# A change to a kernel

A Trainium2 kernel in raw Bass. Each change is traced through the code before it is run; then its result is given, and at the end why.

## The inputs

From the reference program:

~~~python
D_MODEL = 1024
BATCH = 1
SEQ = 256
DEPTH = 2
DEC_BATCH = 8
DEC_SEQ = 1
PAST_LEN = 2048
PAGE_SIZE = 128
MIX_DIM = 2 * D_MODEL
RWKV_DIM = MIX_DIM // 2
RWKV_HEAD = 64
RWKV_HEADS = RWKV_DIM // RWKV_HEAD
DECAY_LORA = 64
AAA_LORA = 64
GATE_LORA = 160
RWKV_PROJ = 3 * RWKV_DIM + DECAY_LORA + AAA_LORA + GATE_LORA
RWKV_GN_EPS = 64e-5
SC_DIM = MIX_DIM // 4
SC_WIDTH = 3
SC_PROJ = 3 * SC_DIM
SSM_DIM = MIX_DIM // 4
SSM_HEADDIM = 64
SSM_HEADS = SSM_DIM // SSM_HEADDIM
SSM_GROUPS = 2
SSM_STATE = 128
SSM_CONV = 4
SSM_CONV_DIM = SSM_DIM + 2 * SSM_GROUPS * SSM_STATE
SSM_PROJ = SSM_DIM + SSM_CONV_DIM + SSM_HEADS
SSD_CHUNK = 128
IN_COLS = RWKV_PROJ + SC_PROJ + SSM_PROJ
D_FF = 2816
NORM_EPS = 1e-6
kernel_name = 'hymba_rwkv7_shortconv_mamba2_macaron_step'
~~~

The reference program's inputs, by name, type and shape:

~~~text
x_prompt: float32 [1, 256, 1024]
x_sample: float32 [8, 1, 1024]
state_rwkv_shift: float32 [2, 8, 3360]
state_rwkv_wkv: float32 [2, 8, 16, 64, 64]
state_sc_buf: float32 [2, 8, 2, 512]
state_ssm_conv: float32 [2, 8, 3, 1024]
state_ssm: float32 [2, 8, 8, 64, 128]
norm_ffn1: float32 [2, 1024]
ffn1_w_in: float32 [2, 1024, 5632]
ffn1_w_out: float32 [2, 2816, 1024]
norm_mix: float32 [2, 1024]
w_in: float32 [2, 1024, 6440]
rwkv_mu: float32 [2, 3360]
rwkv_w0: float32 [2, 1024]
rwkv_w2: float32 [2, 64, 1024]
rwkv_a0: float32 [2, 1024]
rwkv_a2: float32 [2, 64, 1024]
rwkv_g2: float32 [2, 160, 1024]
rwkv_k_k: float32 [2, 1024]
rwkv_k_a: float32 [2, 1024]
rwkv_r_k: float32 [2, 16, 64]
rwkv_ln_w: float32 [2, 1024]
rwkv_ln_b: float32 [2, 1024]
sc_conv_w: float32 [2, 3, 512]
sc_norm: float32 [2, 512]
ssm_conv_w: float32 [2, 4, 1024]
ssm_conv_b: float32 [2, 1024]
ssm_dt_bias: float32 [2, 8]
ssm_A_log: float32 [2, 8]
ssm_D: float32 [2, 8]
ssm_norm: float32 [2, 512]
w_out: float32 [2, 2048, 1024]
norm_ffn2: float32 [2, 1024]
ffn2_w_in: float32 [2, 1024, 5632]
ffn2_w_out: float32 [2, 2816, 1024]
norm_final: float32 [1024]
~~~

## The kernel

This version passes the check below. Parts that the changes do not touch are left out, as marked.

~~~python
from contextlib import ExitStack
import numpy as np
import concourse.bass as bass
from concourse import mybir
F32 = mybir.dt.float32
F32R = mybir.dt.float32r
ALU = mybir.AluOpType
ACT = mybir.ActivationFunctionType
AX = mybir.AxisListType
P = 128
D = 1024
T = 256
NS = 8
N = T + NS
DEPTH = 2
KT = D // P
FF = 2816
FT = FF // P
HS = 64
RT = 8
# ... lines 21 to 28 left out
C = 64
NCH = T // C
NORM_EPS = 1e-6
GN_EPS = 64e-5
DECAY = float(np.exp(-0.5))
LN_SCALE = 2.0 ** 20
LEVELS = (2, 4, 8, 16, 32)
ROWS_A = (("norm_ffn1", 8), ("norm_mix", 8), ("norm_ffn2", 8), ("rwkv_mu", 27), ("rwkv_w0", 8), ("rwkv_a0", 8),
          ("rwkv_k_k", 8), ("rwkv_k_a", 8), ("rwkv_r_k", 8), ("rwkv_ln_w", 8), ("rwkv_ln_b", 8))
ROWS_B = (("sc_conv_w", 12), ("sc_norm", 4), ("ssm_conv_w", 32), ("ssm_conv_b", 8), ("ssm_norm", 4))
# ... lines 39 to 45 left out
def shape_constants():
    i = np.arange(P)
    same = (i[:, None] // C) == (i[None, :] // C)
    parts = {}
    parts["ident"] = np.eye(P)
    parts["mean"] = np.full((P, P), 1.0 / D)
# ... lines 52 to 58 stand in the diff
    parts["levels"] = np.concatenate([level(b).T for b in LEVELS], 1) * 1.0
    t = np.arange(T)
    parts["neg"] = np.concatenate([np.where(t[None, :] >= i[:, None], 0.0, -1e30),
                                   np.where(i[None, :] >= i[:, None], 0.0, -1e30)], 1)
    one = np.zeros((P, 8, P))
    pair = np.zeros((P, 4, P))
# ... lines 65 to 69 left out
    parts["scan"] = np.tile((np.arange(C + 1) > 0) * 1.0, NCH)[None, :].repeat(P, 0)
# ... lines 71 to 85 left out
    def s(self, name):
        if name not in self.named:
            self.named[name] = self.sem(name)
        return self.named[name]
    def sb(self, name, shape, dt=F32):
        return self.ctx.enter_context(self.nc.sbuf_tensor(f"{self.tag}_{name}", shape, dt))
# ... lines 92 to 95 left out
                def _(pool):
                    for s in self.sems:
                        pool.sem_clear(s)
# ... lines 99 to 109 left out
        self.used = st.sem("half_used")
# ... lines 111 to 123 left out
        for (k, c0, w), src in self.pieces[p]:
# ... lines 125 to 131 left out
        p, _, w, k = self.halves[n]
# ... lines 133 to 139 left out
        _, _, w, k = self.halves[n]
# ... lines 141 to 144 left out
        _, _, w, k = self.halves[n]
# ... lines 146 to 153 left out
class Env:
    def const(self, name):
        at, n = CONST_WHERE[name]
        return self.cst[:, at:at + n]
# ... lines 158 to 204 left out
        for it in range(FT // 2):
# ... lines 206 to 226 left out
            def _(sp):
                for p in range(len(pieces)):
                    ws.load(sp, p)
            @block.gpsimd
            def _(pool):
                for n in range(0, OUT, 2):
                    ws.split_lo(pool, n)
# ... lines 234 to 308 left out
def load_stage(nc, env, d):
    with Stage(nc, "load") as st:
        xp = st.sb("x_rows", [P, 2, D])
        xs = st.sb("x_sample_rows", [NS, D])
        cst_in, rows_in, turned = st.sem("cst_in"), st.sem("rows_in"), st.sem("x_turned")
# ... lines 314 to 316 left out
            def _(sp):
                sp.dma_start(env.cst[:], d["cst"]).then_inc(cst_in, 16)
                sp.dma_start(xp[:], d["x_prompt"][0].rearrange("(a p) f -> p a f", p=P)).then_inc(rows_in, 16)
                sp.dma_start(xs[:], d["x_sample"].rearrange("b a f -> (b a) f")).then_inc(rows_in, 16)
            @block.gpsimd
            def _(pool):
                for i, v in enumerate((NORM_EPS, GN_EPS, 1.0)):
                    pool.memset(env.eps[:, i:i + 1], v).then_inc(eps_set, 1)
            @block.tensor
            def _(pe):
                pe.wait_ge(cst_in, 16)
                pe.wait_ge(rows_in, 32)
                for k in range(KT):
                    for a in range(2):
                        pe.transpose(env.ps[:, k, a * P:(a + 1) * P], xp[:, a, k * P:(k + 1) * P], env.const("ident"))
                    pe.transpose(env.ps[:, k, T:N], xs[:, k * P:(k + 1) * P],
                                 env.const("ident")[0:NS, 0:NS]).then_inc(turned, 1)
            @block.vector
            def _(dve):
                for k in range(KT):
                    dve.wait_ge(turned, k + 1)
                    dve.tensor_copy(env.x[:, k], env.ps[:, k, 0:N]).then_inc(copied, 1)
def vector_stage(nc, env, layer, d):
    with Stage(nc, "vec") as st:
        rows = st.sb("vector_rows", [P, 2, P])
# ... lines 342 to 345 left out
        turned, copied, derived = st.sem("rows_turned"), st.sem("cols_copied"), st.sem("cols_derived")
        a_done = st.sem("ssm_a_done")
        loads = []
        for which, group in ((0, ROWS_A), (1, ROWS_B)):
            for name, n in group:
                src = d[name][layer]
                at = COL[name] - which * P
                if name in ("rwkv_r_k", "sc_conv_w", "ssm_conv_w"):
                    src = src.rearrange("a b -> (a b)")
# ... lines 355 to 364 left out
        ps = env.ps
        nb = sum(n for _, n in ROWS_B)
        with nc.Block() as block:
            @block.gpsimd
            def _(pool):
                pool.memset(rows[:], 0.0).then_inc(zeroed, 1)
                pool.memset(shift[:, RWKV_PROJ:XT * P], 0.0).then_inc(zeroed, 1)
            @block.sync
            def _(sp):
                sp.wait_ge(zeroed, 2)
                for dst, src in loads[0::2]:
                    sp.dma_start(dst, src).then_inc(landed, 16)
            @block.scalar
            def _(act):
                act.wait_ge(zeroed, 2)
                for dst, src in loads[1::2]:
                    act.dma_start(dst, src).then_inc(landed, 16)
                act.wait_ge(landed, 16 * len(loads))
                act.activation(env.heads[:, 3:4], env.heads[:, 1:2], ACT.Exp).then_inc(a_done, 1)
            @block.tensor
            def _(pe):
                ident = env.const("ident")
# ... lines 387 to 400 left out
            def _(dve):
                dve.wait_ge(turned, 1)
                dve.tensor_copy(env.cols[:, 0:P + nb], ps[:, 0, 0:P + nb]).then_inc(copied, 1)
                dve.tensor_copy(env.shift[:], ps[:, 1, 0:XT * NS].rearrange("p (m b) -> p m b", b=NS)).then_inc(copied, 1)
                dve.tensor_copy(env.scb[:], ps[:, 2, 0:64].rearrange("p (m j) -> p m j", m=ST)).then_inc(copied, 1)
                dve.tensor_copy(env.conv[:], ps[:, 3, 0:192].rearrange("p (m j) -> p m j", m=8)).then_inc(copied, 1)
                dve.tensor_copy(env.dcol[:], ps[:, 4, 0:4]).then_inc(copied, 1)
                dve.wait_ge(copied, 5)
                dve.tensor_scalar(env.omu[:], env.col("rwkv_mu", 0, XT), -1.0, 1.0, ALU.mult, ALU.add).then_inc(derived, 1)
                dve.tensor_scalar(env.oka[:], env.col("rwkv_k_a", 0, RT), -1.0, 1.0, ALU.mult, ALU.add).then_inc(derived, 1)
                dve.wait_ge(a_done, 1)
                dve.tensor_scalar(env.heads[:, 4:5], env.heads[:, 3:4], -1.0, None, ALU.mult).then_inc(derived, 1)
def final_stage(nc, env, d):
    with Stage(nc, "fin") as st:
        sq, rt, rs = st.sb("fin_sq", [P, KT, N]), st.sb("fin_root", [P, N]), st.sb("fin_rs", [P, N])
        rows, gain = st.sb("gain_rows", [KT, P]), st.sb("gain_cols", [P, KT])
# ... lines 417 to 419 left out
        turned, copied, stored = st.sem("y_turned"), st.sem("y_copied"), st.sem("y_stored")
        ps = env.ps
        with nc.Block() as block:
            @block.sync
            def _(sp):
                sp.dma_start(rows[:], d["norm_final"].rearrange("(r f) -> r f", f=P)).then_inc(gain_in, 16)
                sp.wait_ge(copied, KT)
                sp.dma_start(d["y_prompt"][0].rearrange("(a p) f -> p a f", p=P), yp[:]).then_inc(stored, 16)
                sp.dma_start(d["y_sample"].rearrange("b a f -> (b a) f"), ys[:]).then_inc(stored, 16)
                sp.wait_ge(stored, 32)
            @block.scalar
            def _(act):
                act.activation(sq[:], env.x[:], ACT.Square).then_inc(squared, 1)
                act.wait_ge(summed, 1)
                act.activation(rt[:], ps[:, 6, 0:N], ACT.Sqrt, bias=env.eps[:, 0:1]).then_inc(rooted, 1)
            @block.tensor
            def _(pe):
                ident = env.const("ident")
# ... lines 438 to 466 left out
def projection_stage(nc, env, mix, layer, d):
    with Stage(nc, "proj") as st:
        w = d["w_in"][layer].rearrange("(k p) c -> p k c", p=P)
        pieces, halves, tiles = [], [], []
        def add(c0, widths, kinds):
# ... lines 472 to 479 left out
        for m in range(0, 24, 2):
            c0 = RWKV_PROJ + m * P
            kind = "sc" if m < 12 else ("z" if m < 16 else "xbc")
# ... lines 483 to 492 left out
        ps = env.ps
        with nc.Block() as block:
            @block.sync
            def _(sp):
                for p in range(len(pieces)):
                    ws.load(sp, p)
            @block.gpsimd
            def _(pool):
                pool.memset(prev[:, :, 0:1], 0.0).then_inc(zeroed, 1)
                pool.memset(mix.xs[:, XT - 1], 0.0).then_inc(zeroed, 1)
                pool.memset(mix.last[:, XT - 1], 0.0).then_inc(zeroed, 1)
                pool.memset(mix.xbc[:, :, 0:3], 0.0).then_inc(zeroed, 1)
                for n in range(0, H, 2):
                    ws.split_lo(pool, n)
            @block.scalar
            def _(act):
# ... lines 509 to 514 left out
                for n, (kind, m) in enumerate(tiles):
                    ws.split_hi(act, n + 4)
                    act.wait_ge(ws.used, n + 1)
                    bank, r = ps[:, n % 4, 0:N], halves[n][2]
                    if kind == "rwkv":
# ... lines 520 to 523 left out
                        act.activation(mix.xs[0:r, m], bank[0:r], ACT.Copy,
                                       scale=env.omu[0:r, m:m + 1]).then_inc(act_read, 1)
# ... lines 526 to 553 left out
            def _(pe):
                pe_mean(pe)
                pe_ready(pe)
                for n in range(H):
                    if n >= 4:
                        pe.wait_ge(act_read, n - 3)
                    ws.product(pe, n, ps[0:halves[n][2], n % 4, 0:N], h_hi, h_lo)
# ... lines 561 to 576 left out
def short_mixers_stage(nc, env, mix, layer, d):
    with Stage(nc, "ssm") as st:
        s, ps = st.s, env.ps
        ident, ones, mean = env.const("ident"), env.const("ones"), env.const("mean")
# ... lines 581 to 587 left out
        one_row, cum = st.sb("one_row", [8, T]), st.sb("cum", [8, T])
# ... lines 589 to 595 left out
        outer = st.sb("outer", [P, NS, P])
        diag = st.sb("diag", [P, NS, P])
# ... lines 598 to 605 left out
        with nc.Block() as block:
# ... lines 607 to 628 left out
            def _(pool):
                pool.memset(u[:, :, 0:2], 0.0).then_inc(s("u_zero"), 1)
                pool.memset(one_row[:], 1.0).then_inc(s("one_row"), 1)
                pool.wait_ge(s("spread_in"), 1)
                pool.wait_ge(s("state_in"), 64)
                for m in range(4):
                    dec = spread[:, m, 0:NS].unsqueeze(2).to_broadcast([P, NS, P])
                    pool.tensor_tensor(hst[:, m], hst[:, m], dec, ALU.mult).then_inc(s("hst_decayed"), 1)
            @block.scalar
            def _(act):
# ... lines 639 to 665 left out
                for g in range(2):
                    act.wait_ge(s("ssm_ms"), g + 1)
                    act.wait_ge(s("sc_inv"), 1)
                    act.activation(root[:, g], ps[:, 4 + g, 0:N], ACT.Sqrt, bias=env.eps[:, 0:1],
                                   scale=D / 256).then_inc(s("ssm_root"), 1)
# ... lines 671 to 674 left out
            def _(dve):
# ... lines 676 to 733 left out
                for v in range(4):
                    g, bc = v // 2, v % 2
# ... lines 736 to 818 left out
            def _(pe):
# ... lines 820 to 835 left out
                def row(h):
                    if h >= 2:
                        pe.wait_ge(s("row_read"), h - 1)
                        pe.wait_ge(s("seg_done"), 2 * (h - 1))
                    pe.matmul(ps[:, 7 if h % 2 else 0, 0:T], row8[0:8, h * P:(h + 1) * P], cum[:], start=True,
                              stop=True).then_inc(s("row_ps"), 1)
# ... lines 842 to 919 left out
            def _(sp):
                for p in range(len(pieces)):
                    ws.load(sp, p)
            @block.gpsimd
            def _(pool):
                for n in range(0, len(halves), 2):
                    ws.split_lo(pool, n)
            @block.scalar
            def _(act):
                for n in range(len(halves)):
                    ws.split_hi(act, n)
                    if n < 4:
                        act.activation(yr_hi[:, 2 * n:2 * n + 2], mix.xs[:, 2 * n:2 * n + 2], ACT.Copy).then_inc(y_hi_done, 1)
# ... lines 933 to 947 left out
            def _(pe):
                for n in range(len(halves)):
                    c, second, off = n // 4, n // 2 % 2, n % 2
                    mt = 2 * c + off
                    if mt >= 4 and not second:
                        pe.wait_ge(x_added, mt - 3)
                    if n == 2:
                        pe.wait_ge(y_hi_done, 4)
                        pe.wait_ge(y_lo_done, 4)
                    ws.product(pe, n, env.ps[:, mt % 4, 0:N], (mix.ys_hi, yr_hi)[second], (mix.ys_lo, yr_lo)[second],
                               start=not second, stop=second == 1)
# ... lines 959 to 961 left out
    mix = Mix()
# ... lines 963 to 965 left out
        mix.xs = make(ctx, "xs", [P, XT, N])
        mix.last = make(ctx, "last_rows", [P, XT, 9])
        mix.ys_hi = make(ctx, "y_short_hi", [P, MT - RT, N], F32R)
        mix.ys_lo = make(ctx, "y_short_lo", [P, MT - RT, N], F32R)
# ... lines 970 to 982 left out
        mix.kkn = make("kk_normed", [P, RT, N])
        mix.nb = make("minus_b", [P, RT, N])
        mix.cum = make("cum_decay", [P, RT, NCH, C + 1])
        mix.sws = make("decay_gate_sample", [P, RT, NS])
        mix.g = make("gate", [P, RT, N])
        mix.bonus = make("bonus", [P, RT, N])
# ... lines 989 to 991 left out
def rwkv_prepare(nc, env, mix, layer, d):
    with Stage(nc, "rprep") as st:
        s, ps = st.s, env.ps
# ... lines 995 to 1001 left out
        head = env.const("head")
        with nc.Block() as block:
            @block.sync
            def _(sp):
                sp.dma_start(wa2[0:64, :], d["rwkv_w2"][layer]).then_inc(s("lora_in"), 16)
                sp.dma_start(wa2[64:P, :], d["rwkv_a2"][layer]).then_inc(s("lora_in"), 16)
                sp.dma_start(g2[:], d["rwkv_g2"][layer][0:P]).then_inc(s("lora_in"), 16)
                sp.dma_start(g2b[:], d["rwkv_g2"][layer][P:160]).then_inc(s("lora_in"), 16)
            @block.gpsimd
            def _(pool):
                pool.memset(gates[:, :, :, 0:1], 0.0).then_inc(s("gates_zero"), 1)
                pool.memset(lnb[:], 0.5 * float(np.log(LN_SCALE))).then_inc(s("ln_bias"), 1)
# ... lines 1014 to 1038 left out
            def _(pe):
                pe.wait_ge(s("lora_in"), 64)
                pe.wait_ge(s("lr_done"), 3)
                for p in range(RT):
# ... lines 1043 to 1046 left out
                    pe.matmul(w_ps, wa2[0:64, c], mix.xs[0:64, 24], start=True, stop=True).then_inc(s("lora_ps"), 1)
                    pe.matmul(a_ps, wa2[64:P, c], mix.xs[64:P, 24], start=True, stop=True).then_inc(s("lora_ps"), 1)
                    pe.matmul(g_ps, g2[:, c], mix.xs[:, 25], start=True, stop=False)
                    pe.matmul(g_ps, g2b[:, c], mix.xs[0:32, 26], start=False, stop=True).then_inc(s("lora_ps"), 1)
                pe.wait_ge(s("kk_sq"), 1)
                for p in range(RT):
                    if p >= 2:
                        pe.wait_ge(s("norm_max"), p - 1)
                    pe.matmul(ps[:, 6 + p % 2, 0:N], head, sq[:, p], start=True, stop=True).then_inc(s("norm_ps"), 1)
                pe.wait_ge(s("norm_max"), RT)
                for p in range(RT):
# ... lines 1058 to 1060 left out
                    pe.matmul(ps[:, 6 + p % 2, 0:N], head, rk[:, p % 2], start=True, stop=True).then_inc(s("bonus_ps"), 1)
            @block.vector
            def _(dve):
# ... lines 1064 to 1069 left out
                for p in range(RT):
                    dve.tensor_tensor_scan(mix.cum[:, p].rearrange("p c t -> p (c t)"), env.const("scan"),
                                           gates[:, p].rearrange("p c t -> p (c t)"), 0.0, ALU.mult,
                                           ALU.add).then_inc(s("cum_done"), 1)
                dve.wait_ge(s("lora_read"), 3 * RT)
                for p in range(RT):
                    if p >= 2:
                        dve.wait_ge(s("k_done"), p - 1)
                    dve.tensor_scalar(fac[:, p % 2], mix.nb[:, p], env.col("rwkv_k_a", p), env.oka[:, p:p + 1],
                                      ALU.mult, ALU.add).then_inc(s("fac_done"), 1)
# ... lines 1080 to 1087 left out
                    if p:
                        dve.wait_ge(s("bonus_ps"), p)
                        dve.tensor_tensor(mix.bonus[:, p - 1], v[:, p - 1], ps[:, 6 + (p - 1) % 2, 0:N],
                                          ALU.mult).then_inc(s("bonus_done"), 1)
                dve.wait_ge(s("bonus_ps"), RT)
                dve.tensor_tensor(mix.bonus[:, RT - 1], v[:, RT - 1], ps[:, 6 + (RT - 1) % 2, 0:N],
                                  ALU.mult).then_inc(s("bonus_done"), 1)
                dve.wait_ge(s("norm_inv"), 1)
                dve.tensor_tensor(mix.kkn[:], mix.kkn[:], nrm[:], ALU.mult).then_inc(s("kkn_done"), 1)
                dve.wait_ge(s("kkn_done"), 1)
# ... lines 1098 to 1170 stand in the diff
                    act.activation(dst.rearrange("p a c f -> p (a c f)"), ps[:, TB, 0:w], ACT.Copy).then_inc(s("tok_in"), 1)
                def t1_copy(p, i):
                    n = LV * p + i
                    act.wait_ge(s("t1_ps"), n + 1)
                    if n:
                        act.wait_ge(s("ut_ps"), n)
                    act.activation(t1[:].rearrange("p q t -> p (q t)"), ps[:, T1B, :], ACT.Copy).then_inc(s("t1_in"), 1)
                def x_copy(p):
                    act.wait_ge(s("x_ps"), p + 1)
                    act.activation(x[:, p % 2].rearrange("p q t -> p (q t)"), ps[:, T1B, :], ACT.Copy).then_inc(s("x_in"), 1)
                def rhs_copy(p, c):
                    w, n = half[c % 2], 4 * p + c
                    act.wait_ge(s("rhs_ps"), n + 1)
                    act.activation(rhs[w], ps[w, SB, 0:P], ACT.Copy).then_inc(s("rhs_in"), 1)
                def sa_copy(p, c):
                    w, n = half[c % 2], 4 * p + c
                    act.wait_ge(s("sa_ps"), n + 1)
                    act.activation(sa[w, p % 2, c // 2], ps[w, TB, 0:P], ACT.Copy).then_inc(s("sa_in"), 1)
                def state_copy(p, c):
# ... lines 1190 to 1192 left out
                    if p and c == 0:
                        act.wait_ge(s("fin_ps"), p)
# ... lines 1195 to 1207 stand in the diff
                        if 0 <= l < RT and i:
                            t1_copy(l, i)
                        if c >= 0 and i:
                            state_copy(c, i - 1)
                        if c >= 0 and i < NCH:
# ... lines 1213 to 1215 left out
                        if g < RT and i == LV - 1:
                            tokens(g, 0)
                            tokens(g, 1)
                        if c >= 0 and i < NCH:
                            sa_copy(c, i)
                        if i == 1 and g + 1 < RT:
                            decays(g + 1)
                    if c >= 0:
# ... lines 1224 to 1229 stand in the diff
                    dve.wait_ge(s("g_ps"), 4 * p + j + 1)
                    if p >= 3 and j == 0:
                        dve.wait_ge(s("y_ps"), p - 2)
                    dve.tensor_tensor(gm[:, p % 3, j].rearrange("p (a k) t -> p a (k t)", a=2),
                                      ps[:, GB + j % 2, :].rearrange("p (a t) -> p a t", a=2),
                                      cau[:].unsqueeze(1).to_broadcast([P, 2, 2 * P]), ALU.mult).then_inc(s("masked"), 1)
                def start(p):
                    dve.wait_ge(s("first_done"), p + 1)
                    dve.tensor_tensor(xt[:, p % 3], xt[:, p % 3], ident.unsqueeze(1).to_broadcast([P, 4, P]),
                                      ALU.add).then_inc(s("start"), 1)
                def update(p, i):
                    four = lambda b: ps[:, b, :].rearrange("p (q t) -> p q t", q=4)
                    if i < LV - 1:
                        dve.wait_ge(s("u_ps"), (LV - 1) * p + i + 1)
                        if i:
                            dve.wait_ge(s("x_up"), (LV - 1) * p + i)
                        else:
                            dve.wait_ge(s("x_in"), p + 1)
                        dve.tensor_tensor(x[:, p % 2], x[:, p % 2], four(UB), ALU.add).then_inc(s("x_up"), 1)
                    dve.wait_ge(s("ut_ps"), LV * p + i + 1)
# ... lines 1250 to 1255 stand in the diff
                        if g < RT and i < 4:
# ... lines 1257 to 1262 stand in the diff
                        dve.wait_ge(s("y_ps"), c + 1)
                        dve.tensor_copy(r[:, c, 0:T], ps[:, YB, 0:T]).then_inc(s("y_in"), 1)
            @block.tensor
            def _(pe):
                def turn(p, part):
                    if part:
# ... lines 1269 to 1275 stand in the diff
                            mm = pe.transpose(ps[:, TB, at:at + P], x0[:, cp * P:(cp + 1) * P], ident)
                    mm.then_inc(s("tok_ps"), 1)
                def gram(p, j):
                    h, cp, bank = half[j // 2], j % 2, GB + j % 2
                    c, n = slice(cp * P, cp * P + P), 4 * p + j
                    if n >= 2:
# ... lines 1282 to 1289 stand in the diff
                    if p:
                        pe.wait_ge(s("t1_in"), LV * p)
                    for q in range(4):
                        mm = pe.transpose(ps[:, T1B, q * P:(q + 1) * P], xt[:, p % 3, q], ident)
                    mm.then_inc(s("x_ps"), 1)
                def level_t1(p, i):
                    n = LV * p + i
                    pe.wait_ge(s("lev_done"), n + 1)
                    if i:
                        pe.wait_ge(s("x_up"), (LV - 1) * p + i)
                        pe.wait_ge(s("t1_in"), n)
# ... lines 1301 to 1307 stand in the diff
                    pe.wait_ge(s("t1_in"), n + 1)
                    if n:
                        pe.wait_ge(s("xt_up"), n)
                    if i < LV - 1:
                        for q in range(4):
                            mm = pe.matmul(ps[:, UB, q * P:(q + 1) * P], xt[:, p % 3, q], t1[:, q], start=True, stop=True)
# ... lines 1314 to 1317 left out
                def chunk_rhs(p, c):
                    cp, w, n = c // 2, half[c % 2], 4 * p + c
                    if c == 0:
                        pe.wait_ge(s("xt_up"), LV * (p + 1))
                        pe.wait_ge(s("tok_in"), 2 * p + 2)
                        if p:
                            pe.wait_ge(s("fin_in"), 2 * p)
                    else:
                        pe.wait_ge(s("st_in"), 2 * n)
# ... lines 1327 to 1344 left out
                def chunk_sa(p, c):
# ... lines 1346 to 1354 left out
                    mm.then_inc(s("sa_ps"), 1)
                def chunk_state(p, c):
# ... lines 1357 to 1359 left out
                    pe.matmul(ps[:, SB, 0:P], tok[w, p % 3, 1, cp], tok[w, p % 3, 2, cp], start=c == 0, stop=False)
                    pe.wait_ge(s("sa_in"), n + 1)
                    pe.matmul(ps[:, SB, 0:P], tok[w, p % 3, 0, cp], sa[w, p % 2, cp], start=False,
                              stop=True).then_inc(s("st_ps"), 1)
                    if c % 2:
                        for h in range(2):
                            f = half[h]
                            mm = pe.matmul(ps[f, YB, cp * P:cp * P + P], sa[:, p % 2, cp, f], gm[:, p % 3, 2 * h + cp, 1],
# ... lines 1368 to 1373 stand in the diff
                        if 0 <= l < RT and i:
                            level_t1(l, i)
# ... lines 1376 to 1379 left out
                        if c >= 0 and i < NCH:
# ... lines 1381 to 1389 left out
                        if g < RT and i == LV - 1:
                            turn(g, 1)
                    if c >= 0:
                        pe.wait_ge(s("st_in"), 8 * (c + 1))
                        pe.transpose(ps[:, SB, 0:P], s0[:], ident).then_inc(s("fin_ps"), 1)
                    if g < RT:
                        turn_x(g)
# ... lines 1397 to 1426 stand in the diff
                    act.wait_ge(s("var_ps"), m + 1)
                    act.activation(sq[:, m], ps[:, m % 4, 0:N], ACT.Ln, bias=env.eps[:, 1:2], scale=1.0 / HS).then_inc(s("var_ln"), 1)
                act.wait_ge(s("var_ln"), RT)
# ... lines 1430 to 1444 stand in the diff
                pe.wait_ge(s("dev_sq"), 1)
                for m in range(RT):
                    if m >= 4:
                        pe.wait_ge(s("var_ln"), m - 3)
# ... lines 1449 to 1504 stand in the diff
                                             op0=ALU.mult, op1=ALU.add).then_inc(s("dev_done"), 1)
                dve.wait_ge(s("rstd"), 1)
                dve.tensor_tensor(dev[:], dev[:], sq[:], ALU.mult).then_inc(s("normed"), 1)
                dve.wait_ge(s("normed"), 1)
                for m in range(RT):
# ... lines 1510 to 1516 stand in the diff
    "y_prompt": (1, T, D), "y_sample": (NS, 1, D),
    "p_shift": (DEPTH, 1, RWKV_PROJ), "p_wkv": (DEPTH, 1, 16, HS, HS), "p_sc": (DEPTH, 1, 2, SC),
    "p_conv": (DEPTH, 1, 3, D), "p_ssm": (DEPTH, 1, 8, HS, P),
    "s_shift": (DEPTH, NS, RWKV_PROJ), "s_wkv": (DEPTH, NS, 16, HS, HS), "s_sc": (DEPTH, NS, 2, SC),
    "s_conv": (DEPTH, NS, 3, D), "s_ssm": (DEPTH, NS, 8, HS, P),
}
def trunk(nc, d, stages=("ffn1", "mix", "ffn2")):
    with ExitStack() as ctx:
        def sb(name, shape, dt=F32):
            return ctx.enter_context(nc.sbuf_tensor(name, shape, dt))
        env = Env()
        env.cst = sb("cst", [P, sum(n for _, n in CONST_WHERE.values())])
        env.x = sb("x", [P, KT, N])
        env.eps = sb("eps", [P, 3])
        env.cols = sb("cols", [P, NCOLS])
        env.omu = sb("one_minus_mu", [P, XT])
        env.oka = sb("one_minus_ka", [P, RT])
        env.shift = sb("shift_state", [P, XT, NS])
        env.scb = sb("sc_state", [P, ST, 2 * NS])
        env.conv = sb("conv_state", [P, 8, 3 * NS])
# ... lines 1537 to 1542 stand in the diff
            if "ffn1" in stages:
                ffn_stage(nc, env, layer, "ffn1", "norm_ffn1", d["ffn1_w_in"], d["ffn1_w_out"])
# ... lines 1545 to 1566 left out
~~~

## The check

Each version is built for the chip and then run in the instruction-level simulator with its race detector on. The run must end, and the outputs must be finite and agree with the reference within bounds. A version can fail by a data race, a semaphore race, a deadlock, NaN or inf, wrong values, a read of memory that it has not written, or a refusal by the build. The simulator fills memory that was never written with NaN and refuses most reads of bytes that still belong to an earlier tile.

## Change 1, to the kernel above

~~~diff
--- before.py
+++ after.py
@@ -52,7 +52,6 @@
     parts["ones"] = np.ones((P, P))
     parts["head"] = same * 1.0
     parts["cau2"] = np.concatenate([same & (i[:, None] < i[None, :]), same & (i[:, None] <= i[None, :])], 1) * 1.0
-    parts["eye64"] = np.concatenate([np.eye(C), np.eye(C)], 0)
     def level(b):
         return ((i[:, None] // (2 * b)) == (i[None, :] // (2 * b))) & (i[:, None] % (2 * b) >= b) & (i[None, :] % (2 * b) < b)
     parts["first"] = level(1).T * 1.0
@@ -1098,73 +1097,131 @@
                 dve.scalar_tensor_tensor(out=mix.nb[:], in0=mix.kkn[:], scalar=-1.0, in1=mix.nb[:], op0=ALU.mult,
                                          op1=ALU.mult).then_inc(s("nb_done"), 1)
 def rwkv_pairs(nc, env, mix, layer, d):
-    LV = len(LEVELS)
+    LV, V = len(LEVELS), 5
+    KK, DEC, MB, KEY, REC = range(V)
     with Stage(nc, "pair") as st:
         s, ps = st.s, env.ps
-        pq = st.sb("decays", [P, 4, 2, NCH, C + 1])
+        pq = st.sb("decays", [P, 2, 2, NCH, C + 1])
         ar = st.sb("a_r", [P, 4, 2, T])
-        bk = st.sb("b_k", [P, 4, 2, T])
+        bk = st.sb("b_k", [P, 2, 2, T])
+        cend = st.sb("chunk_decay", [P, RT, NCH])
         tok = st.sb("tok", [P, 3, 3, 2, P])
         gm = st.sb("products", [P, 3, 4, 4, P])
-        lev = st.sb("n_levels", [P, LV, 4, P])
+        lev = st.sb("n_levels", [P, 2, 4, P])
         x = st.sb("inverse", [P, 2, 4, P])
         xt = st.sb("inverse_t", [P, 3, 4, P])
         t1 = st.sb("n_x", [P, 4, P])
         rhs = st.sb("rhs", [P, P])
         sa = st.sb("sa", [P, 2, 2, P])
         s0 = st.sb("state", [P, P])
-        fin = st.sb("final_state", [P, RT, C])
+        fin = st.sb("final_state", [P, 2, C])
+        vecs = st.sb("sample_vecs", [P, RT, V, NS])
+        rows = st.sb("sample_rows", [P, V, NS, HS])
+        state = st.sb("sample_wkv", [P, 2, NS, HS])
+        prod, outer = st.sb("prod", [P, NS, HS]), st.sb("outer", [P, 2, NS, HS])
+        sav = st.sb("sample_sa", [P, NS])
         r, k, v = mix.xs[:, 0:8], mix.xs[:, 8:16], mix.xs[:, 16:24]
         ident, cau = env.const("ident"), env.const("cau2")
         first, levels = env.const("first"), env.const("levels")
         half = (slice(0, C), slice(C, P))
+        sin = d["state_rwkv_wkv"][layer].rearrange("b (m h) i j -> m (h i) b j", h=2)
+        sout = d["s_wkv"][layer].rearrange("b (m h) i j -> m (h i) b j", h=2)
+        fout = d["p_wkv"][layer, 0].rearrange("(m h) i j -> m (h i) j", h=2)
+        STEPS = 8
+        def load_row(e, m, n):
+            for h in range(2):
+                e.dma_start(rows[half[h], n].rearrange("p b j -> p (b j)"),
+                            d["row_scratch"][n, 2 * m + h].rearrange("b j -> (b j)").unsqueeze(0).to_broadcast([C, NS * HS])
+                            ).then_inc(s(f"row{n}_in"), 16)
         T1B, UB, GB, YB, TB, SB = 0, 1, 3, 5, 6, 7
         with nc.Block() as block:
             @block.sync
             def _(sp):
-                sp.wait_ge(s("fin_in"), 2 * RT)
-                sp.dma_start(d["p_wkv"][layer, 0].rearrange("(m h) i j -> (h i) m j", h=2), fin[:]).then_inc(s("stored"), 16)
-                sp.wait_ge(s("stored"), 16)
+                row_mem = d["row_scratch"]
+                sp.wait_ge(s("turned"), 2)
+                flat = rows[:].rearrange("p v b j -> p (v b j)")
+                for n in range(V):
+                    sp.dma_start(row_mem[n].rearrange("f b j -> b f j"),
+                                 flat[n * NS:(n + 1) * NS, 0:D].rearrange("b (f j) -> b f j", j=HS)).then_inc(s("scratch"), 16)
+                sp.wait_ge(s("scratch"), 16 * V)
+                for n in range(V):
+                    load_row(sp, 0, n)
+                for m in range(2):
+                    sp.dma_start(state[:, m], sin[m]).then_inc(s(f"state{m}_in"), 16)
+                for m in range(RT):
+                    for n, used in ((KK, 1), (DEC, 3), (MB, 4), (KEY, 0), (REC, 7)):
+                        if n == KEY:
+                            sp.wait_ge(s("key_row_used"), m + 1)
+                        else:
+                            sp.wait_ge(s("step"), STEPS * m + used)
+                        if m + 1 < RT:
+                            load_row(sp, m + 1, n)
+                        if n == KEY:
+                            sp.wait_ge(s("step"), STEPS * m + 6)
+                            sp.dma_start(sout[m], state[:, m % 2]).then_inc(s("stored"), 16)
+                    if m + 2 < RT:
+                        sp.wait_ge(s("stored"), 16 * (m + 1))
+                        sp.dma_start(state[:, m % 2], sin[m + 2]).then_inc(s(f"state{m % 2}_in"), 16)
+                sp.wait_ge(s("stored"), 16 * RT)
             @block.gpsimd
             def _(pool):
+                pool.tensor_copy(vecs[:, :, KK], mix.kkn[:, :, T:N]).then_inc(s("vecs"), 1)
+                pool.tensor_copy(vecs[:, :, MB], mix.nb[:, :, T:N]).then_inc(s("vecs"), 1)
+                pool.tensor_copy(vecs[:, :, KEY], k[:, :, T:N]).then_inc(s("vecs"), 1)
+                pool.tensor_copy(vecs[:, :, REC], r[:, :, T:N]).then_inc(s("vecs"), 1)
                 def weigh(p):
                     b4 = p % 4
                     pool.wait_ge(s("pq_done"), 2 * p + 2)
                     if p >= 4:
                         pool.wait_ge(s("y_ps"), p - 3)
+                    if p >= 2:
+                        pool.wait_ge(s("tok_ps"), 2 * (p - 1))
                     c4 = lambda a: a.rearrange("p (c t) -> p c t", c=NCH)
-                    dec, inv = pq[:, b4, 0], pq[:, b4, 1, :, 1:C + 1]
+                    dec, inv = pq[:, p % 2, 0], pq[:, p % 2, 1, :, 1:C + 1]
                     for out, x0, x1 in ((ar[:, b4, 0], mix.kkn[:, p, 0:T], dec[:, :, 0:C]),
-                                        (bk[:, b4, 0], mix.nb[:, p, 0:T], inv),
+                                        (bk[:, p % 2, 0], mix.nb[:, p, 0:T], inv),
                                         (ar[:, b4, 1], r[:, p, 0:T], dec[:, :, 1:C + 1]),
-                                        (bk[:, b4, 1], k[:, p, 0:T], inv)):
+                                        (bk[:, p % 2, 1], k[:, p, 0:T], inv)):
                         pool.tensor_tensor(c4(out), c4(x0), x1, ALU.mult).then_inc(s("weighed"), 1)
                 pool.memset(s0[:], 0.0).then_inc(s("zeroed"), 1)
+                def level(p, i):
+                    n = LV * p + i
+                    if n >= 2:
+                        pool.wait_ge(s("t1_ps"), n - 1)
+                    pool.tensor_tensor(lev[:, n % 2], gm[:, p % 3, :, 0],
+                                       levels[:, i * P:(i + 1) * P].unsqueeze(1).to_broadcast([P, 4, P]),
+                                       ALU.mult).then_inc(s("lev_done"), 1)
+                def key_row(m):
+                    pool.wait_ge(s(f"row{KEY}_in"), 32 * (m + 1))
+                    if m:
+                        pool.wait_ge(s("step"), STEPS * (m - 1) + 6)
+                    pool.tensor_tensor(outer[:, 1], rows[:, KEY], v[:, m, T:N].unsqueeze(2).to_broadcast([P, NS, HS]),
+                                       ALU.mult).then_inc(s("key_row_used"), 1)
                 weigh(0)
-                for p in range(RT):
-                    if p + 1 < RT:
-                        weigh(p + 1)
-                    pool.wait_ge(s("masked"), 4 * p + 4)
-                    nt = gm[:, p % 3, :, 0]
-                    def level(i):
-                        if p:
-                            pool.wait_ge(s("t1_ps"), LV * (p - 1) + i + 1)
-                        pool.tensor_tensor(lev[:, i], nt, levels[:, i * P:(i + 1) * P].unsqueeze(1).to_broadcast([P, 4, P]),
-                                           ALU.mult).then_inc(s("lev_done"), 1)
-                    if p >= 3:
-                        pool.wait_ge(s("sa_ps"), 4 * (p - 2))
-                    pool.tensor_tensor(xt[:, p % 3], nt, first[:].unsqueeze(1).to_broadcast([P, 4, P]),
-                                       ALU.mult).then_inc(s("first_done"), 1)
-                    for i in range(LV):
-                        level(i)
+                for g in range(RT + 1):
+                    l = g - 1
+                    if l >= 0:
+                        level(l, 1)
+                    if g + 1 < RT:
+                        weigh(g + 1)
+                    if l >= 0:
+                        key_row(l)
+                        for i in range(2, LV):
+                            level(l, i)
+                    if g < RT:
+                        pool.wait_ge(s("masked"), 4 * g + 4)
+                        if g >= 3:
+                            pool.wait_ge(s("sa_ps"), 4 * (g - 2))
+                        pool.tensor_tensor(xt[:, g % 3], gm[:, g % 3, :, 0], first[:].unsqueeze(1).to_broadcast([P, 4, P]),
+                                           ALU.mult).then_inc(s("first_done"), 1)
+                        level(g, 0)
             @block.scalar
             def _(act):
                 def decays(p):
-                    if p >= 4:
-                        act.wait_ge(s("st_in"), 8 * (p - 3))
-                        act.wait_ge(s("weighed"), 4 * (p - 3))
+                    if p >= 2:
+                        act.wait_ge(s("weighed"), 4 * (p - 1))
                     for i, sign in enumerate((-DECAY, DECAY)):
-                        act.activation(pq[:, p % 4, i], mix.cum[:, p], ACT.Exp, scale=sign).then_inc(s("pq_done"), 1)
+                        act.activation(pq[:, p % 2, i], mix.cum[:, p], ACT.Exp, scale=sign).then_inc(s("pq_done"), 1)
                 def tokens(p, part):
                     act.wait_ge(s("tok_ps"), 2 * p + part + 1)
                     dst, w = (tok[:, p % 3, 0:2], 512) if part == 0 else (tok[:, p % 3, 2:3], T)
@@ -1195,13 +1252,24 @@
                     for h in range(2):
                         q = half[h]
                         act.activation(s0[q, q], ps[q, SB, q], ACT.Copy,
-                                       scale=pq[q, p % 4, 0, c, C:C + 1]).then_inc(s("st_in"), 1)
+                                       scale=cend[q, p, c:c + 1]).then_inc(s("st_in"), 1)
                 def final_copy(p):
                     act.wait_ge(s("fin_ps"), p + 1)
+                    if p >= 2:
+                        act.wait_ge(s(f"fin{p % 2}_stored"), 16 * (p // 2))
                     for h in range(2):
                         q = half[h]
-                        act.activation(fin[q, p], ps[q, SB, q], ACT.Copy).then_inc(s("fin_in"), 1)
+                        act.activation(fin[q, p % 2], ps[q, SB, q], ACT.Copy).then_inc(s("fin_in"), 1)
+                    act.wait_ge(s("fin_in"), 2 * p + 2)
+                    act.dma_start(fout[p], fin[:, p % 2]).then_inc(s(f"fin{p % 2}_stored"), 16)
                 decays(0)
+                act.activation(vecs[:, :, DEC], mix.sws[:], ACT.Exp, scale=-DECAY).then_inc(s("vecs"), 1)
+                act.activation(cend[:], mix.cum[:, :, :, C], ACT.Exp, scale=-DECAY).then_inc(s("cend"), 1)
+                act.wait_ge(s("vecs_ps"), 1)
+                for i in range(2):
+                    act.activation(rows[0:V * NS].rearrange("p v b j -> p (v b j)")[:, i * 512:(i + 1) * 512],
+                                   ps[0:V * NS, UB + i, :], ACT.Copy).then_inc(s("turned"), 1)
+                act.wait_ge(s("cend"), 1)
                 for g in range(RT + 2):
                     l, c = g - 1, g - 2
                     for i in range(LV):
@@ -1224,6 +1292,8 @@
                         final_copy(c)
                     if g < RT:
                         x_copy(g)
+                for i in range(2):
+                    act.wait_ge(s(f"fin{i}_stored"), 16 * (RT // 2))
             @block.vector
             def _(dve):
                 def mask(p, j):
@@ -1250,6 +1320,34 @@
                     if i:
                         dve.wait_ge(s("xt_up"), LV * p + i)
                     dve.tensor_tensor(xt[:, p % 3], xt[:, p % 3], four(UB + 1), ALU.add).then_inc(s("xt_up"), 1)
+                wide = lambda a: a.unsqueeze(2).to_broadcast([P, NS, HS])
+                def step(m, i):
+                    st0, n = state[:, m % 2], STEPS * m + i
+                    if n:
+                        dve.wait_ge(s("step"), n)
+                    if i == 0:
+                        dve.wait_ge(s(f"state{m % 2}_in"), 16 * (m // 2 + 1))
+                        dve.wait_ge(s(f"row{KK}_in"), 32 * (m + 1))
+                        op = dve.tensor_tensor(prod[:], st0, rows[:, KK], ALU.mult)
+                    elif i == 1:
+                        op = dve.tensor_reduce(sav[:], prod[:], AX.X, ALU.add)
+                    elif i == 2:
+                        dve.wait_ge(s(f"row{DEC}_in"), 32 * (m + 1))
+                        op = dve.tensor_tensor(st0, st0, rows[:, DEC], ALU.mult)
+                    elif i == 3:
+                        dve.wait_ge(s(f"row{MB}_in"), 32 * (m + 1))
+                        op = dve.tensor_tensor(outer[:, 0], rows[:, MB], wide(sav[:]), ALU.mult)
+                    elif i == 4:
+                        op = dve.tensor_tensor(st0, st0, outer[:, 0], ALU.add)
+                    elif i == 5:
+                        dve.wait_ge(s("key_row_used"), m + 1)
+                        op = dve.tensor_tensor(st0, st0, outer[:, 1], ALU.add)
+                    elif i == 6:
+                        dve.wait_ge(s(f"row{REC}_in"), 32 * (m + 1))
+                        op = dve.tensor_tensor(prod[:], st0, rows[:, REC], ALU.mult)
+                    else:
+                        op = dve.tensor_reduce(r[:, m, T:N], prod[:], AX.X, ALU.add)
+                    op.then_inc(s("step"), 1)
                 for g in range(RT + 2):
                     l, c = g - 1, g - 2
                     for i in range(LV):
@@ -1257,6 +1355,9 @@
                             mask(g, i)
                         if 0 <= l < RT:
                             update(l, i)
+                            if i:
+                                step(l, 2 * i - 2)
+                                step(l, 2 * i - 1)
                     if g < RT:
                         start(g)
                     if c >= 0:
@@ -1269,7 +1370,7 @@
                         pe.wait_ge(s("tok_in"), 2 * p + 1)
                     elif p >= 2:
                         pe.wait_ge(s("sa_in"), 4 * (p - 1))
-                    src = [bk[:, p % 4, 0], bk[:, p % 4, 1]] if part == 0 else [v[:, p]]
+                    src = [bk[:, p % 2, 0], bk[:, p % 2, 1]] if part == 0 else [v[:, p]]
                     for i, x0 in enumerate(src):
                         for cp in range(2):
                             at = (2 * i + cp) * P
@@ -1282,8 +1383,8 @@
                         pe.wait_ge(s("masked"), n - 1)
                     if j == 0:
                         pe.wait_ge(s("weighed"), 4 * p + 4)
-                    pe.matmul(ps[:, bank, 0:T], bk[h, p % 4, 0, c], ar[h, p % 4, :, c], start=True, stop=True)
-                    pe.matmul(ps[:, bank, T:2 * T], bk[h, p % 4, 1, c], ar[h, p % 4, :, c], start=True,
+                    pe.matmul(ps[:, bank, 0:T], bk[h, p % 2, 0, c], ar[h, p % 4, :, c], start=True, stop=True)
+                    pe.matmul(ps[:, bank, T:2 * T], bk[h, p % 2, 1, c], ar[h, p % 4, :, c], start=True,
                               stop=True).then_inc(s("g_ps"), 1)
                 def turn_x(p):
                     pe.wait_ge(s("start"), p + 1)
@@ -1301,7 +1402,7 @@
                     else:
                         pe.wait_ge(s("x_in"), p + 1)
                     for q in range(4):
-                        mm = pe.matmul(ps[:, T1B, q * P:(q + 1) * P], lev[:, i, q], x[:, p % 2, q], start=True, stop=True)
+                        mm = pe.matmul(ps[:, T1B, q * P:(q + 1) * P], lev[:, n % 2, q], x[:, p % 2, q], start=True, stop=True)
                     mm.then_inc(s("t1_ps"), 1)
                 def level_u(p, i):
                     n = LV * p + i
@@ -1368,6 +1469,12 @@
                                            start=False, stop=c == 3, skip_group_check=True)
                         if c == 3:
                             mm.then_inc(s("y_ps"), 1)
+                pe.wait_ge(s("vecs"), V)
+                for m in range(RT):
+                    mm = pe.transpose(ps[0:V * NS, UB + m // 4, m % 4 * P:m % 4 * P + P],
+                                      vecs[:, m].rearrange("p v b -> p (v b)"), ident)
+                mm.then_inc(s("vecs_ps"), 1)
+                pe.wait_ge(s("turned"), 2)
                 for g in range(RT + 2):
                     l, c = g - 1, g - 2
                     for i in range(LV):
@@ -1397,30 +1504,11 @@
 def rwkv_finish(nc, env, mix, layer, d):
     with Stage(nc, "rfin") as st:
         s, ps = st.s, env.ps
-        state = st.sb("sample_wkv", [P, RT, NS, HS])
-        eye = st.sb("eye64", [P, HS])
-        diag = st.sb("diag", [P, 2, NS, HS])
-        prod, outer = st.sb("prod", [P, NS, HS]), st.sb("outer", [P, NS, HS])
-        sav = st.sb("sample_sa", [P, RT, NS])
-        wdec = st.sb("sample_decay", [P, RT, NS])
         dev, sq = st.sb("deviation", [P, RT, N]), st.sb("dev_sq", [P, RT, N])
-        y, k, v = mix.xs[:, 0:8], mix.xs[:, 8:16], mix.xs[:, 16:24]
-        ident, head = env.const("ident"), env.const("head")
-        sin = d["state_rwkv_wkv"][layer].rearrange("b (m h) i j -> m (h i) b j", h=2)
-        sout = d["s_wkv"][layer].rearrange("b (m h) i j -> m (h i) b j", h=2)
-        V = 5
+        y, head = mix.xs[:, 0:8], env.const("head")
         with nc.Block() as block:
-            @block.sync
-            def _(sp):
-                for m in range(RT):
-                    sp.dma_start(state[:, m], sin[m]).then_inc(s("state_in"), 16)
-                for m in range(RT):
-                    sp.wait_ge(s("state_new"), m + 1)
-                    sp.dma_start(sout[m], state[:, m]).then_inc(s("stored"), 16)
-                sp.wait_ge(s("stored"), 16 * RT)
             @block.scalar
             def _(act):
-                act.activation(wdec[:], mix.sws[:], ACT.Exp, scale=-DECAY).then_inc(s("wdec_done"), 1)
                 act.wait_ge(s("dev_done"), RT)
                 act.activation(sq[:], dev[:], ACT.Square).then_inc(s("dev_sq"), 1)
                 for m in range(RT):
@@ -1430,15 +1518,7 @@
                 act.activation(sq[:], sq[:], ACT.Exp, scale=-0.5).then_inc(s("rstd"), 1)
             @block.tensor
             def _(pe):
-                for n in range(RT * V):
-                    pe.wait_ge(s("diag_done"), n + 1)
-                    if n >= 4:
-                        pe.wait_ge(s("row_used"), n - 3)
-                    pe.matmul(ps[:, n % 4, :], head, diag[:, n % 2].rearrange("p b j -> p (b j)"), start=True,
-                              stop=True).then_inc(s("row_ps"), 1)
-                pe.wait_ge(s("row_used"), RT * V)
                 for m in range(RT):
-                    pe.wait_ge(s("y_ready"), 1)
                     if m >= 4:
                         pe.wait_ge(s("dev_done"), m - 3)
                     pe.matmul(ps[:, 4 + m % 4, 0:N], head, y[:, m], start=True, stop=True).then_inc(s("mean_ps"), 1)
@@ -1449,56 +1529,6 @@
                     pe.matmul(ps[:, m % 4, 0:N], head, sq[:, m], start=True, stop=True).then_inc(s("var_ps"), 1)
             @block.vector
             def _(dve):
-                dve.tensor_tensor(eye[:], ident[:, 0:HS], ident[:, HS:P], ALU.add).then_inc(s("eye"), 1)
-                dve.wait_ge(s("eye"), 1)
-                dve.wait_ge(s("wdec_done"), 1)
-                n = [0]
-                def row_diag(vec):
-                    i = n[0]
-                    if i >= 2:
-                        dve.wait_ge(s("row_ps"), i - 1)
-                    dve.tensor_tensor(diag[:, i % 2], eye[:].unsqueeze(1).to_broadcast([P, NS, HS]),
-                                      vec.unsqueeze(2).to_broadcast([P, NS, HS]), ALU.mult).then_inc(s("diag_done"), 1)
-                    n[0] += 1
-                chain = [0]
-                def step(ins):
-                    chain[0] += 1
-                    ins.then_inc(s("step"), 1)
-                    dve.wait_ge(s("step"), chain[0])
-                def row(i):
-                    return ps[:, i % 4, :].rearrange("p (b j) -> p b j", b=NS)
-                for m in range(RT):
-                    i = V * m
-                    vecs = (mix.kkn[:, m, T:N], wdec[:, m], mix.nb[:, m, T:N], k[:, m, T:N], y[:, m, T:N])
-                    stt = state[:, m]
-                    bc = lambda a: a.unsqueeze(2).to_broadcast([P, NS, HS])
-                    row_diag(vecs[0])
-                    row_diag(vecs[1])
-                    dve.wait_ge(s("row_ps"), i + 1)
-                    if m == 0:
-                        dve.wait_ge(s("state_in"), 16 * RT)
-                    dve.tensor_tensor(prod[:], stt, row(i), ALU.mult).then_inc(s("row_used"), 1)
-                    row_diag(vecs[2])
-                    dve.wait_ge(s("row_used"), i + 1)
-                    step(dve.tensor_reduce(sav[:, m], prod[:], AX.X, ALU.add))
-                    dve.wait_ge(s("row_ps"), i + 2)
-                    dve.tensor_tensor(stt, stt, row(i + 1), ALU.mult).then_inc(s("row_used"), 1)
-                    row_diag(vecs[3])
-                    dve.wait_ge(s("row_ps"), i + 3)
-                    dve.tensor_tensor(outer[:], row(i + 2), bc(sav[:, m]), ALU.mult).then_inc(s("row_used"), 1)
-                    row_diag(vecs[4])
-                    dve.wait_ge(s("row_used"), i + 3)
-                    step(dve.tensor_tensor(stt, stt, outer[:], ALU.add))
-                    dve.wait_ge(s("row_ps"), i + 4)
-                    dve.tensor_tensor(outer[:], row(i + 3), bc(v[:, m, T:N]), ALU.mult).then_inc(s("row_used"), 1)
-                    dve.wait_ge(s("row_used"), i + 4)
-                    dve.tensor_tensor(stt, stt, outer[:], ALU.add).then_inc(s("state_new"), 1)
-                    dve.wait_ge(s("state_new"), m + 1)
-                    dve.wait_ge(s("row_ps"), i + 5)
-                    dve.tensor_tensor(prod[:], stt, row(i + 4), ALU.mult).then_inc(s("row_used"), 1)
-                    dve.wait_ge(s("row_used"), i + 5)
-                    step(dve.tensor_reduce(sav[:, m], prod[:], AX.X, ALU.add))
-                dve.tensor_copy(y[:, :, T:N], sav[:]).then_inc(s("y_ready"), 1)
                 for m in range(RT):
                     dve.wait_ge(s("mean_ps"), m + 1)
                     dve.scalar_tensor_tensor(out=dev[:, m], in0=ps[:, 4 + m % 4, 0:N], scalar=-1.0 / HS, in1=y[:, m],
@@ -1510,7 +1540,8 @@
                     dve.tensor_scalar(dev[:, m], dev[:, m], env.col("rwkv_ln_w", m), env.col("rwkv_ln_b", m), ALU.mult,
                                       ALU.add).then_inc(s("affine"), 1)
                 dve.wait_ge(s("affine"), RT)
-                step(dve.tensor_tensor(dev[:], dev[:], mix.bonus[:], ALU.add))
+                dve.tensor_tensor(dev[:], dev[:], mix.bonus[:], ALU.add).then_inc(s("with_bonus"), 1)
+                dve.wait_ge(s("with_bonus"), 1)
                 for m in range(RT):
                     dve.tensor_tensor(y[:, m], dev[:, m], mix.g[:, m], ALU.mult).then_inc(s("y_out"), 1)
 OUTS = {
@@ -1537,6 +1568,7 @@
         env.heads = sb("ssm_heads", [8, 5])
         env.dcol = sb("ssm_d", [P, 4])
         env.ps = ctx.enter_context(nc.psum_tensor("ps", [P, 8, 512], F32))
+        d["row_scratch"] = nc.dram_tensor("row_scratch", (5, 16, NS, HS), F32, kind="Internal").ap()
         load_stage(nc, env, d)
         with nc.Fori(0, DEPTH) as layer:
             vector_stage(nc, env, layer, d)
~~~

### Trace

1. Hunks in order.
   - Constant `eye64` goes.
   - In `rwkv_pairs`, `pq` and `bk` go from 4 slots to 2, `lev` from 5 to 2, and `fin` from 8 to 2. New tiles are `cend`, `vecs`, `rows`, `state`, `prod`, `outer` and `sav`.
   - SP sends turned rows through DRAM `row_scratch` and streams rows and state.
   - Pool packs `vecs`, forms the key product and reorders its levels.
   - ACT computes `cend`, evacuates banks 1 and 2, and stores `fin`.
   - DVE gains `step`; PE gains eight transposes.
   - `rwkv_finish` loses the sample recurrence and its waits. `trunk` gains the DRAM tensor.

2. Names and space. `rwkv_finish` built `eye` from `ident`, so no printed line reads `eye64`; hidden readers are undecided. In the pair stage, shrinkage is 4160 (`pq`) + 4096 (`bk`) + 6144 (`lev`) + 1536 (`fin`) = 15936 bytes. Additions are 128+1280+10240+4096+2048+4096+32 = 21920 bytes. Net growth is 5984, less 256 for `eye64`, so 5728. The stage tiles sum to 92128 bytes. The printed residents come to roughly 115000, giving about 207000 against about 208 KiB. Hidden `make` lines prevent an exact total, so a small risk stays open.

3. Row layout. `vecs[:, m]` is [128, 40] and transposes to `ps[0:40, UB + m // 4, ...]`. For m=0 that is bank 1, columns 0:128; for m=7 it is bank 2, columns 384:512. ACT copies each bank's 512 columns to flat columns 0:1024 of `rows[0:40]`. Partition v*8+b, column m*128+h*64+j is head 2m+h. SP reads `flat[n*NS:(n+1)*NS, 0:D]` and writes [16,8,64] as f, b, j. `load_row` reads `[n, 2*m+h]` into the matching half. The index match is exact. The transposes do not accumulate, and their fp32 operands are legal.

4. Start-up order. `vecs` gets four Pool increments and one from ACT, and PE waits for V=5, the full total. ACT runs `decays(0)`, DEC and `cend` before waiting for `vecs_ps`, so no cycle forms. PE then waits `turned` 2 before any level uses banks 1 and 2, so no bank conflict arises there. SP waits `turned` 2, then `scratch` 80. Only the full count of five DMAs meets that, so both the DRAM writes and the source reads of `rows` are over before `load_row` overwrites them. The Trainium skill's DMA page asks for exactly this completion wait between dependent DMAs.

5. Can a row semaphore be met by the wrong DMA? Each `row{n}_in` gets two DMAs per m. For m=0 the wait is 32, and m=1 is issued only after `step` 1 (KK), 3 (DEC), 4 (MB), `key_row_used` 1 or `step` 7 (REC). Those consumers already passed 32. For m=7 the wait is 256 and no further load follows. No early completion can stand in.

6. State slots. `state0_in` is waited at 16, 32, 48, 64 for m=0, 2, 4, 6. Step 5 finishes the state, and `step` >= 8m+6 precedes the store. Step 6 only reads beside that store. The reload with m+2 follows both `step` 8m+7 and `stored` 16(m+1), and store m+1 is issued later. Final `stored` is 128 = 16·8. Both slots close.

7. DVE chain. Each step waits for its predecessor's `step` count, which covers same-engine read-after-write on `prod`, `sav` and `st0`, and the reuse of `prod` at the next m. `outer[:,1]` is written by Pool. For m=1 it waits `step` 6, meaning step 5 of m=0 has read it; for m=7 it waits 54. The arithmetic matches the removed block: reduce with kkn, decay, add mb·sa, add k·v, reduce with r. Step 7 writes `r[:, m, T:N]`, whose only earlier reader here, the Pool pack into `vecs`, precedes the row through `vecs`, `vecs_ps`, `turned` and `row_in`.

8. Ring `bk` with two slots. At p=2 Pool waits `tok_ps` >= 2, so both turns of p=0 are done. Do the gram reads escape? Pool's iteration before `weigh(p)` waited `masked` 4(p-2)+4, and each mask waited `g_ps`, so all four grams of p-2 have completed. For p=7 the figures are `tok_ps` 12 and `masked` 24. `ar` keeps four slots with its `y_ps` wait.

9. Ring `pq`. `decays(2)` waits `weighed` 4, the whole of `weigh(0)`. `state_copy` formerly held the slot longer, but it now reads `cend[q, p, c:c+1]`, the same exp of `cum[..., C]`, after ACT's `cend` wait. No printed reader of `pq` outlives the ring.

10. Ring `lev`. n=2 (l=0, i=2) waits `t1_ps` 1; n=5 waits 4; n=39 waits 38. Each means product n-2 has finished, and PE reads `lev[:, n % 2]`. Is `gm` overwritten before a late `level(l,4)`? `mask(p)` waits `y_ps` p-2. That product follows `xt_up` for all levels of p-3, hence `lev_done` for its last one. `first_done` still waits `sa_ps` before reusing `xt`.

11. Deadlock walk.
    - At g=1 Pool runs `level(0,1)`, then `weigh(2)`, which needs `pq_done` 6 from ACT's `decays(2)` at i=1. ACT needs `t1_copy(0,1)` first, which needs `level(0,1)`, already ahead of `weigh`.
    - `key_row(0)` needs only the initial KEY load, and `level(0,2)` follows. DVE waits for the key product at step 5 (i=3), after that.
    - `first(1)` needs `masked` 8 from DVE at i=3; that mask precedes steps 4 and 5. `level(1,0)` n=5 needs `t1_ps` 4, PE's i=3 work.
    - At g=8 there is no `weigh` or `first`, only l=7. Key row 7 needs SP's load after `key_row_used` 7 and DVE `step` 54, both from g=7.
    - SP's waits rise in the order 1, 3, 4, key, 6, 7 of each m. No backward edge appears; hidden PE lines are unchanged.

12. `fin` slots. p=2 waits `fin0_stored` 16 and p=7 waits `fin1_stored` 48. The DMA waits `fin_in` 2p+2, and the end waits 64 on each. Each slot has its own semaphore, and `fout[p]` keeps (h i) on partitions.

13. `rwkv_finish`. The removed waits `y_ready`, `row_used`, `wdec_done` and `state_in` belonged to removed writers. Sample y is now written in the preceding stage, and steps up to 64 are seen by SP only to 63. Step 7 of m=7 is DVE's own last `step`, followed by the block's end, as are the `y_in` writes from the same queue. Mean products use banks 4–7 and variances 0–3. The bonus add has its own `with_bonus` wait before the gate multiply.

14. Weighing. The riskiest new access is the reuse of `rows` as both the DRAM source and the row destination, closed by `sp.wait_ge(s("scratch"), 16 * V)`. Next is the two-slot `bk`, closed by `tok_ps` and `masked`. The SBUF total and any hidden use of `eye64` remain as residual risks. The forecast is that the version should pass.

Verdict before the run: it passes the check (chance of passing: 82 in 100).

### Result

The version passed the check.

## Why change 1 passed

A near version failed with a semaphore race:

~~~text
SemaphoreRace: DVE (I-7307) waits for semaphore $242 pair_state_in >= 16, which can be met by SP (I-6392) (incremented it to 16) and also by SP (I-6397) (incremented it to 32): on hardware the wait may pass after either.
~~~

From that version to this one:

~~~diff
--- before.py
+++ after.py
@@ -1148,5 +1148,5 @@
                     load_row(sp, 0, n)
                 for m in range(2):
-                    sp.dma_start(state[:, m], sin[m]).then_inc(s("state_in"), 16)
+                    sp.dma_start(state[:, m], sin[m]).then_inc(s(f"state{m}_in"), 16)
                 for m in range(RT):
                     for n, used in ((KK, 1), (DEC, 3), (MB, 4), (KEY, 0), (REC, 7)):
@@ -1162,5 +1162,5 @@
                     if m + 2 < RT:
                         sp.wait_ge(s("stored"), 16 * (m + 1))
-                        sp.dma_start(state[:, m % 2], sin[m + 2]).then_inc(s("state_in"), 16)
+                        sp.dma_start(state[:, m % 2], sin[m + 2]).then_inc(s(f"state{m % 2}_in"), 16)
                 sp.wait_ge(s("stored"), 16 * RT)
             @block.gpsimd
@@ -1257,10 +1257,10 @@
                     act.wait_ge(s("fin_ps"), p + 1)
                     if p >= 2:
-                        act.wait_ge(s("fin_stored"), 16 * (p - 1))
+                        act.wait_ge(s(f"fin{p % 2}_stored"), 16 * (p // 2))
                     for h in range(2):
                         q = half[h]
                         act.activation(fin[q, p % 2], ps[q, SB, q], ACT.Copy).then_inc(s("fin_in"), 1)
                     act.wait_ge(s("fin_in"), 2 * p + 2)
-                    act.dma_start(fout[p], fin[:, p % 2]).then_inc(s("fin_stored"), 16)
+                    act.dma_start(fout[p], fin[:, p % 2]).then_inc(s(f"fin{p % 2}_stored"), 16)
                 decays(0)
                 act.activation(vecs[:, :, DEC], mix.sws[:], ACT.Exp, scale=-DECAY).then_inc(s("vecs"), 1)
@@ -1293,5 +1293,6 @@
                     if g < RT:
                         x_copy(g)
-                act.wait_ge(s("fin_stored"), 16 * RT)
+                for i in range(2):
+                    act.wait_ge(s(f"fin{i}_stored"), 16 * (RT // 2))
             @block.vector
             def _(dve):
@@ -1326,5 +1327,5 @@
                         dve.wait_ge(s("step"), n)
                     if i == 0:
-                        dve.wait_ge(s("state_in"), 16 * (m + 1))
+                        dve.wait_ge(s(f"state{m % 2}_in"), 16 * (m // 2 + 1))
                         dve.wait_ge(s(f"row{KK}_in"), 32 * (m + 1))
                         op = dve.tensor_tensor(prod[:], st0, rows[:, KK], ALU.mult)
~~~

The easiest place to break is the start of the `state` ring. SP issues `sin[0]` and `sin[1]` back to back, with no wait between them, while DVE's `step(0, 0)` needs only slot 0.

The line that keeps it right is `.then_inc(s(f"state{m}_in"), 16)`, paired with `dve.wait_ge(s(f"state{m % 2}_in"), 16 * (m // 2 + 1))`. `state0_in` >= 16 can then be met only by the load of `sin[0]`. The next increment of `state0_in`, from `sin[2]`, is issued after `step` 7 and `stored` 16, so DVE has passed its first wait. The reloads keep the same parity.

The near version put both initial loads on `state_in` and waited for 16. Its message names that wait, met by I-6392 (to 16) or by I-6397 (to 32). These are likely the loads of `sin[0]` and `sin[1]`.

The message fits the checker's rule for DMAs that each add 16 to one semaphore: an increment that a wait does not count must be ordered after that wait or after the increments that it counts. The Trainium skill's DMA page gives the chip's reason: a DMA's engines finish independently, so two DMAs in flight on one semaphore can fill a count before the first has fully landed. DVE could then multiply a partly loaded slot; that wrong read was not run.

The trace in hindsight. The forecast was right. Step 6 decided the matter the near version exposes: its `state0_in` counts 16, 32, 48, 64 recount correctly, and each reload follows `stored` 16(m+1). It does not say that the two initial loads are in flight together. The question "Can a row semaphore be met by the wrong DMA?" was asked in step 5 for rows only, and step 14 ranked `rows` and `bk` as riskiest instead.

Recounted: net growth 5984 bytes, stage tiles 92128, `level` waits 1, 4, 38, `key_row` waits 6 and 54, and SP's last `step` wait 63.

Step 2 rested on an estimate of residents and on unseen `eye64` uses; step 11 rested partly on hidden PE lines. The pass settles the space, name and deadlock doubts for the build and simulator.

To carry over. When a change prefetches several DMAs into a ring, check for each wait below the total whether a DMA on that semaphore that the wait does not count is ordered after neither the wait nor the increments that it counts; one semaphore per slot holds when each reload is ordered behind the consumer's earlier wait.
